# A change to a kernel

A Trainium2 kernel in Tile. Each change is traced through the code before it is run; then its result is given, and at the end why.

## The inputs

From the reference program:

~~~python
D_MODEL = 1024
BATCH = 1
SEQ = 512
DEPTH = 1
N_META = 16
SSM_WIDTH = 1024
SSM_GROUP = 16
SSM_GROUPS = SSM_WIDTH // SSM_GROUP
SSM_STATE = 64
DT_MIN = 1e-3
DT_MAX = 1e-1
HGRN_WIDTH = 1024
HGRN_HEAD_DIM = 128
HGRN_HEADS = HGRN_WIDTH // HGRN_HEAD_DIM
HGRN_CHUNK = 16
D_FF = 2816
CONV_WIDTH = 3
EPS = 1e-6
IN_COLS = SSM_WIDTH + 4 * HGRN_WIDTH + 2 * D_MODEL
GRID_W = 64
N_MEM = 256
HEAD_DIM = 64
NA_HEADS = 6
NA_WIDTH = NA_HEADS * HEAD_DIM
NA_WIN_ROWS = 8
NA_WIN_COLS = 16
RW_HEADS = 6
RW_WIDTH = RW_HEADS * HEAD_DIM
DECAY_LORA = 64
AAA_LORA = 64
GATE_LORA = 128
MEM_HEADS = 4
MEM_WIDTH = MEM_HEADS * HEAD_DIM
N_BRANCH = 3
N_EXPERTS = 16
EC_CAPACITY = 2
EXPERT_FF = 2 * D_MODEL
RMS_EPS = 1e-6
GN_EPS = 64e-5
IN_WIDTHS = (NA_WIDTH, NA_WIDTH, NA_WIDTH, RW_WIDTH, RW_WIDTH, RW_WIDTH, DECAY_LORA, AAA_LORA, GATE_LORA, MEM_WIDTH, D_MODEL, D_MODEL, D_MODEL)
D_IN = sum(IN_WIDTHS)
_drawn_inputs = setup_inputs
def setup_inputs(seed=0):
    out = dict(first_inputs(seed))
    for name, value in second_inputs(seed + 1).items():
        if name != "x":
            out[name + "_2"] = value
    return out
def setup_inputs(seed=0):
    import zlib
    import numpy as np
    out = dict(_drawn_inputs(seed))
    spreads = {}
    factors = {'ssm_lambda_re': 64.0,
     'ssm_b_re': 3.042,
     'ssm_b_im': 3.367,
     'ssm_c_re': 3.165,
     'ssm_c_im': 3.294,
     'hgrn_norm_g': 4.797,
     'ffn_norm_g': 2.764,
     'conv_b': 4.631,
     'norm_mix_g_2': 3.333,
     'norm_mem_g_2': 8.0,
     'na_rpb_2': 32.689,
     'rw_mu_w_2': 25.702,
     'rw_w2_2': 2.913,
     'rw_a0_2': 3.421,
     'rw_k_k_2': 55.52,
     'rw_k_a_2': 5.349,
     'rw_ln_g_2': 44.136,
     'rw_ln_b_2': 58.128,
     'norm_ffn_g_2': 11.905,
     'norm_final_g_2': 7.766}
    for name, (base, spread) in spreads.items():
        noise = np.random.default_rng([zlib.crc32(name.encode()), seed]).standard_normal(out[name].shape)
        drawn = base * np.exp(spread * noise) if base else spread * noise
        out[name] = jnp.asarray(drawn.astype(out[name].dtype))
    for name, factor in factors.items():
        out[name] = (out[name] * factor).astype(out[name].dtype)
    return out
~~~

## The kernel

This version passes the check below. Parts that the changes do not touch are left out, as marked.

~~~python
import math
from contextlib import ExitStack
import numpy as np
import concourse.bass as bass
import concourse.tile as tile
from concourse import mybir
F32 = mybir.dt.float32
F32R = mybir.dt.float32r
BF16 = mybir.dt.bfloat16
I32 = mybir.dt.int32
AF = mybir.ActivationFunctionType
ALU = mybir.AluOpType
AX = mybir.AxisListType
PSUM = bass.MemoryType.PSUM
DRAM = bass.MemoryType.DRAM
D = 1024
L1 = 528
LT = 516
# ... lines 19 to 25 stand in the diff
    def __enter__(self):
        k, tc = self.k, self.k.tc
        self.g = ExitStack()
        k.tp = self.g.enter_context(tc.tile_pool(name="t" + self.name, bufs=1))
        k.acc = self.g.enter_context(tc.tile_pool(name="a" + self.name, bufs=self.na, space=PSUM))
# ... lines 31 to 33 left out
class Kern:
    def __init__(self, tc, ap, ctx):
# ... lines 36 to 42 left out
        self.dr = ctx.enter_context(tc.tile_pool(name="dr", bufs=1, space=DRAM))
    def phase(self, name, acc=2, ps=4):
# ... lines 45 to 47 left out
    def nm(self, s):
        self.n += 1
        return f"{s}_{self.n}"
    def B(self, shape, tag, dt=F32):
        return self.big.tile(shape, dt, tag=tag, name=self.nm(tag))
    def T(self, shape, tag, dt=F32, bufs=1):
        return self.tp.tile(shape, dt, tag=tag, name=self.nm(tag), bufs=max(bufs, TWO.get(tag, 1)))
    def PS(self, shape, tag="ps"):
        return self.ps.tile(shape, F32, tag=tag, name=self.nm(tag))
    def ACC(self):
        return self.acc.tile([128, 2, 512], F32, tag="acc", name=self.nm("acc"))
    def ACC1(self):
        return self.acc.tile([128, 512], F32, tag="acc1", name=self.nm("acc1"))
    def consts(self):
        nc = self.nc
        self.ident = self.B([128, 128], "ident")
# ... lines 64 to 66 left out
        self.pv = self.B([128, PV_W], "pv")
# ... lines 68 to 71 left out
    def split(self, hi, lo, src, eng=None):
# ... lines 73 to 100 left out
    def dense(self, src, z, off=0, width=264):
        w = self.load_w(src, 8)
        acc = self.ACC()
# ... lines 104 to 106 left out
    def sumsq(self, srcs, n, w):
        nc = self.nc
        acc = self.ACC() if n == 2 else self.ACC1().unsqueeze(1)
        nk = len(srcs)
        for k, s in enumerate(srcs):
            sq = self.T([128, self.nw], self.nt[k % 2])
# ... lines 113 to 121 left out
        nc.scalar.activation(out, out, AF.Exp, scale=-0.5)
# ... lines 123 to 126 left out
    def rsqrt_small(self, out, x, t):
        v = self.nc.vector
        ti = t.bitcast(I32)
        oi = out.bitcast(I32)
        v.tensor_scalar(ti, x.bitcast(I32), 1, None, ALU.logical_shift_right)
        v.tensor_scalar(oi, ti, -1, 0x5F3759DF, ALU.mult, ALU.add)
        for _ in range(3):
            v.tensor_tensor(t, out, out, ALU.mult)
            v.scalar_tensor_tensor(t, t, -0.5, x, ALU.mult, ALU.mult)
            v.scalar_tensor_tensor(out, t, 1.5, out, ALU.add, ALU.mult)
    def rstd(self, srcs, n, w):
        ms = self.sumsq(srcs, n, w)
        r = self.T([128, n, w], self.nt[4])
        tmp = self.T([128, n, w], self.nt[5])
# ... lines 141 to 165 left out
    def s5_params(self):
# ... lines 167 to 179 left out
        dt, mag, th, kk, r = t(), t(), t(), t(), t()
# ... lines 181 to 196 left out
        nc.scalar.activation(sh, r, AF.Sin, scale=0.5)
# ... lines 198 to 259 left out
        ps_ = slice(8 * qt, 8 * qt + 8)
# ... lines 261 to 272 left out
        for pr in range(8):
# ... lines 274 to 332 left out
        ps_ = slice(8 * qt, 8 * qt + 8)
# ... lines 334 to 427 left out
    def hgrn_head(self, h, z, yb, alt=None):
        nc = self.nc
        v = nc.vector
        W = self.ap["w_in"]
        def T(tag, shape=(128, 17, 32), dt=F32, bufs=1):
            if alt is not None and tag in alt:
                n = 1
                for d in shape[1:]:
                    n *= d
                x = alt[tag][0:shape[0], 0:n]
                if len(shape) == 3:
                    x = x.rearrange("p (a b) -> p a b", a=shape[1])
                return x
            return self.T(list(shape), tag, dt, bufs)
# ... lines 442 to 448 left out
        nc.scalar.activation(fb, accf, AF.Tanh, scale=0.5)
# ... lines 450 to 457 left out
        nc.scalar.activation(sg, accg, AF.Tanh, scale=0.5)
# ... lines 459 to 464 left out
        cum = T("hcum")
        v.tensor_tensor_scan(flat(cum), flat(self.reset), flat(lf), 0.0, ALU.mult, ALU.add)
        v.tensor_tensor(lf, cum, bc(cum[:, :, 15:16], [128, 17, 32]), ALU.subtract)
        A = T("hA")
        nc.scalar.activation(flat(A), flat(lf), AF.Exp)
        Bm = T("hB")
        nc.scalar.activation(flat(Bm), flat(lf), AF.Exp, scale=-1.0)
# ... lines 472 to 480 left out
        ko = T("hlf")
# ... lines 482 to 488 left out
        PT = self.PT[h % 2]
# ... lines 490 to 492 left out
        pt = self.PS([128, 4, 128])
# ... lines 494 to 496 left out
        pt = self.PS([128, 4, 128])
# ... lines 498 to 526 left out
        ss = T("hss", (128, 5))
# ... lines 528 to 533 left out
        rs = T("hrs", (128, 5))
# ... lines 535 to 538 left out
        on = T("hon", (128, 5, 128))
        v.tensor_tensor(on[:, 0:4], o, bc(rs[:, 0:4].unsqueeze(2), [128, 4, 128]), ALU.mult)
        v.tensor_scalar(on[0:32, 4], om[0:32, 0], rs[0:32, 4:5], None, ALU.mult)
        pt = self.PS([128, 4, 128])
# ... lines 543 to 554 left out
        A = self.ap
# ... lines 556 to 668 left out
    def dense2(self, srcs, z, evac, nk=8):
        for i, src in enumerate(srcs):
            w = self.load_w(src, nk)
            acc = self.ACC1()
            self.mm3(acc, w, z, nk, slice(0, 512))
            evac(i, acc)
# ... lines 675 to 677 left out
        nc.vector.tensor_reduce(m, s, AX.X, ALU.max, negate=True)
        for i in range(n):
            nc.scalar.activation(s[:, i], s[:, i], AF.Exp, bias=m[:, i:i + 1], accum_out=ssum[:, i:i + 1])
    def attn_tail(self, s, n, vt, out):
        nc = self.nc
        pt = self.PS([128, n, 2, 128])
# ... lines 684 to 686 left out
        P = self.T([128, n, 2, 128], "attP", bufs=2)
# ... lines 688 to 691 left out
    def na(self, z, yh, yl):
        nc = self.nc
        v = nc.vector
        W = self.ap["w_in_2"]
        mask = self.T([128, 4, 32], "namask")
# ... lines 697 to 699 left out
        for pr in range(3):
            t = {}
            def ev(i, acc):
                x = self.T([128, 512], ("naq", "nak", "nav")[i])
                t[i] = x
                xv = x.rearrange("p (w r) -> p w r", r=8)
                av = acc.rearrange("p (r w) -> p w r", r=8)
                if i == 0:
                    nc.scalar.activation(xv, av[:, ::-1, ::-1], AF.Copy, scale=0.125)
                else:
                    nc.scalar.copy(xv, av)
# ... lines 711 to 722 left out
            for hh in range(2):
                h = 2 * pr + hh
                p0 = 64 * hh
                bt = self.T([128, 8, 48], "nabt", bufs=2)
                src = self.ap["rpb"][h]
# ... lines 728 to 753 left out
            pv = p.rearrange("p b (w r) -> p (b w) r", r=8)[:, ::-1, ::-1]
# ... lines 755 to 758 left out
    def mem_kv(self):
# ... lines 760 to 768 left out
        W = self.ap["w_mem_kv_2"]
        acc = self.ACC1().rearrange("p (j t) -> p j t", j=2)
# ... lines 771 to 774 left out
        acc = self.ACC1().rearrange("p (j t) -> p j t", j=2)
# ... lines 776 to 786 left out
    def mem_attn(self, z, yh, yl):
        nc = self.nc
        v = nc.vector
        qs = []
        def ev(i, acc):
            x = self.T([128, 512], ("naq", "nak")[i])
            nc.scalar.activation(x, acc, AF.Copy, scale=0.125)
            qs.append(x)
        self.dense2([self.ap["w_in_2"][:, 2560 + 128 * i:2688 + 128 * i] for i in range(2)], z, ev)
        for pr in range(2):
# ... lines 797 to 819 left out
            for b in range(4):
                nc.tensor.transpose(p[:, b], ot[:, b].rearrange("p h d -> p (h d)"), self.ident)
            self.split(yh[:, pr], yl[:, pr], p.rearrange("p b t -> p (b t)"))
    def rw_setup(self, z):
        nc = self.nc
        v = nc.vector
        W = self.ap["w_in_2"]
        prm = self.T([128, 8, 6], "rwprm")
        nc.sync.dma_start(prm, self.ap["rwprm"])
        self.prm = prm
        self.om = self.T([128, 3, 6], "rwom")
        v.tensor_scalar(self.om, prm[:, 0:3], -1.0, 1.0, ALU.mult, ALU.add)
        self.wa0 = self.T([128, 2, 6], "rwwa0")
        v.tensor_scalar(self.wa0, prm[:, 3:5], 0.5, None, ALU.mult)
        self.oka = self.T([128, 6], "rwoka")
        v.tensor_scalar(self.oka, prm[:, 6], -1.0, 1.0, ALU.mult, ALU.add)
        mul = self.T([128, 4], "rwmul")
        nc.sync.dma_start(mul[:, 0:2], self.ap["rwmul"])
        v.tensor_scalar(mul[:, 2:4], mul[:, 0:2], -1.0, 1.0, ALU.mult, ALU.add)
# ... lines 839 to 1101 stand in the diff
        y = self.yacc.rearrange("p a h v -> p (a h) v")
        g2 = self.T([128, 384], "rwwa2")
        nc.sync.dma_start(g2, self.ap["rwg2"])
        sg = self.T([128, 512], "x3")
        def ev(i, acc):
            nc.scalar.activation(sg, acc, AF.Tanh, scale=0.5)
            v.tensor_scalar(sg, sg, 0.5, 0.5, ALU.mult, ALU.add)
        self.dense2([self.ap["w_in_2"][:, 2432:2560]], z, ev)
        mn = self.T([128, 24], "rwmn")
# ... lines 1111 to 1117 stand in the diff
        nc.scalar.activation(sq, y, AF.Square)
        v.tensor_reduce(vr, sq, AX.X, ALU.add)
        v.tensor_scalar(vr, vr, 1.0 / 64, 64e-5, ALU.mult, ALU.add)
        self.rsqrt_small(rs, vr, t)
        v.tensor_tensor(y, y, bc(rs.unsqueeze(2), [128, 24, 64]), ALU.mult)
        for pr in range(3):
            p = self.PS([128, 4, 128])
            for a in range(4):
# ... lines 1126 to 1132 stand in the diff
            self.split(yh[:, pr], yl[:, pr], o)
    def merge_units(self, z, gate, wname, y, nk, tags, first):
        A = self.ap
        v = self.nc.vector
        def unit(j):
            c = slice(128 * j, 128 * j + 128)
            t = self.T([128, 512], tags[j % 2])
            def ev1(i, acc):
                self.nc.scalar.activation(t, acc, AF.Tanh, scale=0.5)
            def ev2(i, acc):
                v.scalar_tensor_tensor(t, t, 1.0, acc, ALU.add, ALU.mult)
                m = self.merged[:, j]
                if first:
                    self.nc.scalar.copy(m, t)
                else:
                    v.tensor_tensor(m, m, t, ALU.add)
            self.dense2([A["w_in_2"][:, gate + 128 * j:gate + 128 * j + 128]], z, ev1)
            self.dense2([A[wname][:, c]], y, ev2, nk)
        return [lambda j=j: unit(j) for j in range(8)]
    def second(self, x):
        nc = self.nc
        mid = ExitStack()
        mp = mid.enter_context(self.tc.tile_pool(name="mid", bufs=1))
        self.nw = 512
        xd = self.dr.tile([1024, 512], F32, name="xd")
        zh = self.B([128, 8, 512], "Z1", F32R)
        zl = self.B([128, 8, 512], "A1", F32R)
# ... lines 1160 to 1166 stand in the diff
            nc.sync.dma_start(xd.rearrange("(k p) t -> p k t", p=128), x)
            self.norm_split(x, "mix_g2", 0, 1, 512, zh, zl)
            self.mem_kv()
            self.na(z, yh, yl)
            self.mem_attn(z, mem_h, mem_l)
        with self.phase("2b", 2, 6):
            self.merged = self.B([128, 8, 512], "Z2")
            fill = self.merge_units(z, 2816, "w_branch_na_2", (yh, yl), 3, ("g0", "g0"), True)
            fill += self.merge_units(z, 4864, "w_branch_mem_2", (mem_h, mem_l), 2, ("g0", "g0"), False)
            def filler(n):
                for _ in range(n):
                    if fill:
# ... lines 1179 to 1190 stand in the diff
            self.rw_out(z, rh, rl)
            for u in self.merge_units(z, 3840, "w_branch_rw_2", (rh, rl), 3, ("g0", "g0"), False):
# ... lines 1193 to 1195 left out
    def tok_rstd(self, x, rs):
        nc = self.nc
        ss = self.T([128, 4], "mss")
        t = self.T([128, 4], "mst")
        for b in range(4):
            j = self.T([128, D], "mjunk")
            nc.scalar.activation(j, x[:, b], AF.Square, accum_out=ss[:, b:b + 1])
        nc.vector.tensor_scalar(ss, ss, 1.0 / D, EPS, ALU.mult, ALU.add)
        self.rsqrt_small(rs, ss, t)
    def moe(self, xd):
        nc = self.nc
        v = nc.vector
        A = self.ap
        with self.phase("2c", 2, 6):
# ... lines 1210 to 1223 left out
            x2 = self.B([128, 4, D], "A1")
            lg = self.PS([16, 512])
            def ev(j, acc):
                xj = self.T([128, 512], "mact", bufs=2)
                v.scalar_tensor_tensor(xj, acc, 0.5, xr[j], ALU.mult, ALU.add)
                pt = self.PS([128, 4, 128])
                for b in range(4):
                    nc.tensor.transpose(pt[:, b], xj[:, 128 * b:128 * b + 128], self.ident)
                nc.scalar.copy(x2[:, :, 128 * j:128 * j + 128], pt)
                nc.tensor.matmul(lg, wr[:, j], xj, start=(j == 0), stop=(j == 7))
# ... lines 1234 to 1239 left out
            rs = self.T([128, 4], "mrs")
# ... lines 1241 to 1264 left out
            ps_ = self.PS([128, 4, 16])
# ... lines 1266 to 1333 left out
        v.tensor_scalar(gt, a, t, 0.0, ALU.is_gt, ALU.add, accum_out=ng)
        v.tensor_scalar(m, a, t, None, ALU.is_ge)
        v.tensor_tensor(eq, m, gt, ALU.subtract)
        one = self.T([128, 512], "ma8")
# ... lines 1338 to 1344 left out
    def experts(self, xe, tv, slot, x2, cst):
        nc = self.nc
        v = nc.vector
        A = self.ap
# ... lines 1349 to 1358 left out
        for e in range(16):
            es = slice(64 * e, 64 * e + 64)
            pb = self.PS([128, 512])
# ... lines 1362 to 1364 left out
            py = self.ACC1()
            for f in range(2):
# ... lines 1367 to 1381 left out
                pt = self.PS([128, 4, 128])
# ... lines 1383 to 1404 left out
PV_W = 0
# ... lines 1406 to 1416 left out
def layout(I):
    I = {k: np.asarray(v) for k, v in I.items()}
# ... lines 1419 to 1421 left out
    pv = np.zeros((128, PV_W), f)
# ... lines 1423 to 1444 left out
    ld = np.repeat(I["ssm_log_dt"][0].reshape(32, 2).T[:, None], 64, 1).reshape(128, 32)
# ... lines 1446 to 1454 left out
    sd = np.zeros((32, 64, 16), f)
    d = I["ssm_d"][0].reshape(64, 16)
    for hh in range(16):
        sd[16 + hh, :, hh] = d[:, hh]
    o["sdd"] = sd.reshape(32, 1024)
    for n in ("w_in", "ssm_w_glu", "w_ssm_proj", "w_hgrn_proj", "w_out", "w_up", "w_down"):
        o[n] = np.ascontiguousarray(I[n][0])
    for n in ("w_in", "w_mem_kv", "w_branch_na", "w_branch_rw", "w_branch_mem", "w_out"):
        o[n + "_2"] = np.ascontiguousarray(I[n + "_2"][0])
# ... lines 1464 to 1466 left out
    mu = I["rw_mu_rkv_2"][0]
    one = lambda n: I["rw_" + n + "_2"][0]
    o["rwprm"] = np.ascontiguousarray(np.stack(
        [dk(mu[:, i]) for i in range(3)] + [dk(one("w0")), dk(one("a0")), dk(one("k_k")), dk(one("k_a")), dk(one("r_k").reshape(384))], 1))
    o["rwmul"] = np.ascontiguousarray(np.concatenate([one("mu_w"), one("mu_a")], 1).T)
    o["rwwa2"] = np.ascontiguousarray(np.concatenate([one("w2").transpose(1, 0, 2), one("a2").transpose(1, 0, 2)], 0))
    o["rwg2"] = np.ascontiguousarray(one("g2"))
    i64 = np.arange(64)
# ... lines 1475 to 1493 stand in the diff
    o["rpb"] = np.ascontiguousarray(np.stack([rp[:, :, i:i + 48] for i in range(16)], 1))
    w = np.arange(64)
    cs = np.clip(w - 8, 0, 48)
    mk = np.zeros((4, 16, 8, 32), f)
    for b in range(4):
        col = 63 - (16 * b + np.arange(16))
        key = (32, 24, 8, 0)[b] + np.arange(32)
        ok = (key[None, :] >= cs[col][:, None]) & (key[None, :] < cs[col][:, None] + 16)
        mk[b] = np.where(ok, 0.0, -1e30)[:, None]
    o["namask"] = np.ascontiguousarray(mk.reshape(4, 128, 32).transpose(1, 0, 2))
    s = np.arange(32)
    o["cmask"] = np.tile((s[:, None] <= s[None, :]).astype(np.int32), (4, 1))
    o["w_router_2"] = np.ascontiguousarray(I["w_router_2"][0])
    o["ffn_g2"] = np.ascontiguousarray(I["norm_ffn_g_2"].reshape(1, 1024))
    o["final_g2"] = np.ascontiguousarray(I["norm_final_g_2"].reshape(1, 1024))
    for n in ("gate", "up", "down"):
        o[f"w_exp_{n}_2"] = I[f"w_exp_{n}_2"][0]
    p = np.arange(128)
    o["moec"] = np.concatenate([
# ... lines 1513 to 1528 left out
~~~

## The check

Each version is built for the chip and then run in the instruction-level simulator with its race detector on. The run must end, and the outputs must be finite and agree with the reference within bounds. A version can fail by a data race, a semaphore race, a deadlock, NaN or inf, wrong values, a read of memory that it has not written, or a refusal by the build. The simulator fills memory that was never written with NaN and refuses most reads of bytes that still belong to an earlier tile. Tile gives a tile its slot at its first write; tiles of one tag take their slots in the order in which the code first writes them, while other ready work may be reordered; a deadlock over slots is found when the kernel is built. The race detector takes semaphore waits and drains, with what follows from them, as order. Queue order serves between TensorE's matmuls and transposes, except in the row-tile case below; on another engine it does not order a compute instruction's write after an earlier compute instruction's read, whatever the distance. It also counts as data races, when nothing orders them, two engines on one PSUM bank and 32-partition quadrant, reads included; two matmuls from different row tiles of one tiling mode into one bank and quadrant; and two Pool instructions in which different Q7 cores both read or both write the same 16 partitions, the cores being counted from each operand's start partition. A wait on an engine's compute instruction covers its earlier compute instructions. Most reads of SBUF or PSUM bytes last written under another tensor's name are refused, padding included.

## Change 1, to the kernel above

~~~diff
--- before.py
+++ after.py
@@ -19,7 +19,7 @@
 EPS = 1e-6
 def bc(ap, shape):
     return ap.to_broadcast(shape)
-TWO = {"rwr": 2, "rwk": 2}
+TWO = {}
 class _Phase:
     def __init__(self, k, name, acc, ps):
         self.k, self.name, self.na, self.np = k, name, acc, ps
@@ -839,263 +839,263 @@
         wa2 = self.T([128, 2, 384], "rwwa2")
         nc.sync.dma_start(wa2, self.ap["rwwa2"])
         self.wa2 = wa2
-        self.rwm = self.T([128, 5, 64], "rwmask")
+        self.rwm = self.T([128, 4, 64], "rwmask")
         nc.sync.dma_start(self.rwm, self.ap["rwmask"])
-        self.fold = self.T([128, 64], "rwfold")
-        nc.sync.dma_start(self.fold, self.ap["fold"])
         self.bd = self.T([128, 128], "rwbd")
         nc.sync.dma_start(self.bd, self.ap["bd64"])
-        self.sel = self.T([128, 2, 4], "rwsel")
-        nc.sync.dma_start(self.sel, self.ap["rwsel"])
         self.rwreset = self.T([128, 8, 64], "rwreset", BF16)
         nc.gpsimd.memset(self.rwreset, 1.0)
-        nc.gpsimd.memset(self.rwreset[0:64, :, 0:1], 0.0)
-        nc.gpsimd.memset(self.rwreset[64:128, :, 63:64], 0.0)
+        nc.gpsimd.memset(self.rwreset[:, :, 0:1], 0.0)
         sl = self.B([128, 4096], "A5")
         self.lm = [sl[:, 0:512], sl[:, 512:1024]]
         self.yacc = sl[:, 1024:2560].rearrange("p (a h v) -> p a h v", a=4, h=6)
         self.bonus = sl[:, 2560:4096].rearrange("p (a t) -> p a t", a=3)
-        lat = self.T([128, 512], "x0")
-        self.dense2([W[:, 2304:2432]], z, lambda i, acc: nc.scalar.copy(lat, acc))
+        lat = [self.T([128, 512], "x0", bufs=2), self.T([128, 512], "x0", bufs=2)]
+        def ev(i, acc):
+            nc.scalar.copy(lat[0], acc)
+            nc.scalar.copy(lat[1], acc[:, ::-1])
+        self.dense2([W[:, 2304:2432]], z, ev)
         for d in range(2):
             o = self.lm[d]
-            v.tensor_scalar(o, lat, mul[:, 2 + d:3 + d], None, ALU.mult)
-            dst, src = (slice(1, 512), slice(0, 511)) if d == 0 else (slice(0, 511), slice(1, 512))
-            v.scalar_tensor_tensor(o[:, dst], lat[:, src], mul[:, d:d + 1], o[:, dst], ALU.mult, ALU.add)
+            v.tensor_scalar(o, lat[d], mul[:, 2 + d:3 + d], None, ALU.mult)
+            v.scalar_tensor_tensor(o[:, 1:], lat[d][:, :-1], mul[:, d:d + 1], o[:, 1:], ALU.mult, ALU.add)
             nc.scalar.activation(o[0:64], o[0:64], AF.Tanh)
         t = self.B([128, 4096], "A2")
-        self.rwA = t[:, 0:2048].rearrange("p (h c t) -> p h c t", h=2, c=8)
-        self.rwB = t[:, 2048:4096].rearrange("p (h c t) -> p h c t", h=2, c=8)
-        t = self.B([128, 4096], "A3")
-        self.rwQ = t[:, 0:2048].rearrange("p (d u t) -> p d u t", d=2, u=16)
-        self.rwX = t[:, 2048:4096].rearrange("p (d u t) -> p d u t", d=2, u=16)
-        self.rwW = self.B([128, 4, 1024], "A4")
-        self.selT = self.rwW[64:68, 3, 512:768].rearrange("p (h m) -> p h m", h=2)
-        nc.sync.dma_start(self.selT, self.ap["rwselT"])
-    def rw_prep(self, pr, z):
-        nc = self.nc
-        v = nc.vector
-        g = nc.gpsimd
+        self.rwA = t[:, 0:2048].rearrange("p (b c t) -> p b c t", b=2, c=8)
+        self.rwB = t[:, 2048:4096].rearrange("p (b c t) -> p b c t", b=2, c=8)
+        self.rwQ, self.rwX = [], []
+        for n in ("A3", "A4"):
+            t = self.B([128, 4096], n)
+            self.rwQ.append(t[:, 0:3072].rearrange("p (d c t) -> p d c t", d=2, c=8))
+            self.rwX.append(t[:, 3072:4096].rearrange("p (d c t) -> p d c t", d=2, c=8))
+        zt = self.T([128, 520], "x2")
+        nc.gpsimd.memset(zt, 0.0)
+        self.rwdm = []
+        for i in range(2):
+            m = self.dr.tile([66560], F32, name=self.nm("rwdm"))
+            ds = [self.dr.tile([66560], F32, name=self.nm("rwdd")) for _ in range(2)]
+            for x in ds:
+                nc.gpsimd.dma_start(x.rearrange("(p f) -> p f", p=128), zt)
+            self.rwdm.append((m, ds))
+    def rw_mix(self, pr, z):
+        nc = self.nc
+        v = nc.vector
         W = self.ap["w_in_2"]
-        AR, BK = self.rwA, self.rwB
-        vch = self.T([128, 2, 512], "rwv")
-        mixed = {}
+        out = [[None] * 3, [None] * 3]
         def ev(i, acc):
             for hh in range(2):
                 h = 2 * pr + hh
-                xx = self.T([128, 512], "x0")
-                for d in range(2):
-                    nc.scalar.copy(xx[64 * d:64 * d + 64], acc[64 * hh:64 * hh + 64])
-                o = vch[:, hh] if i == 2 else self.T([128, 512], ("rwr", "rwk")[i], bufs=2)
+                xx = self.T([128, 512], "x0", bufs=2)
+                a = acc[64 * hh:64 * hh + 64]
+                nc.scalar.copy(xx[0:64], a)
+                nc.scalar.copy(xx[64:128], a[:, ::-1])
+                o = self.T([128, 512], ("rwr", "rwk", "rwv")[i], bufs=2)
                 v.tensor_scalar(o, xx, self.om[:, i, h:h + 1], None, ALU.mult)
-                mu = self.prm[:, i, h:h + 1]
-                v.scalar_tensor_tensor(o[0:64, 1:], xx[0:64, :-1], mu[0:64], o[0:64, 1:], ALU.mult, ALU.add)
-                v.scalar_tensor_tensor(o[64:, :-1], xx[64:, 1:], mu[64:], o[64:, :-1], ALU.mult, ALU.add)
-                mixed[i, hh] = o
+                v.scalar_tensor_tensor(o[:, 1:], xx[:, :-1], self.prm[:, i, h:h + 1], o[:, 1:], ALU.mult, ALU.add)
+                out[hh][i] = o
         self.dense2([W[:, 1152 + 384 * i + 128 * pr:1280 + 384 * i + 128 * pr] for i in range(3)], z, ev)
-        kks = []
-        ss = self.PS([128, 512])
-        for hh in range(2):
-            h = 2 * pr + hh
-            kk = self.T([128, 512], "rwkk", bufs=2)
-            v.tensor_scalar(kk, mixed[1, hh], self.prm[:, 5, h:h + 1], None, ALU.mult)
-            sq = self.T([128, 512], ("x2", "x3")[hh])
-            nc.scalar.activation(sq, kk, AF.Square)
-            nc.tensor.matmul(ss[0:4], self.sel[:, hh], sq, start=(hh == 0), stop=(hh == 1))
-            kks.append(kk)
-        s4 = self.T([4, 512], "x4")
-        rs = self.rwW[64:68, 3, 0:512]
-        t4 = self.T([4, 512], "x5")
-        v.tensor_scalar(s4, ss[0:4], 1e-24, None, ALU.max)
-        self.rsqrt_small(rs, s4, t4)
-        pc = self.T([128, 2, 8], "rwpc", bufs=2)
-        for hh in range(2):
-            h = 2 * pr + hh
-            kk, r, k = kks[hh], mixed[0, hh], mixed[1, hh]
-            pw = self.PS([128, 512])
-            pa = self.PS([128, 512])
+        return out
+    def rw_elem(self, h, r, k, vch):
+        nc = self.nc
+        v = nc.vector
+        g = nc.gpsimd
+        AR, BK = self.rwA[:, h % 2], self.rwB[:, h % 2]
+        ch = lambda t: t.rearrange("p (c t) -> p c t", c=8)
+        kk = self.T([128, 512], "rwkk")
+        v.tensor_scalar(kk, k, self.prm[:, 5, h:h + 1], None, ALU.mult)
+        sq = self.T([128, 512], "x2")
+        nc.scalar.activation(sq, kk, AF.Square)
+        pn = self.PS([128, 4, 2])
+        for b in range(4):
+            nc.tensor.matmul(pn[:, b], sq[:, 128 * b:128 * b + 128], self.bd[:, 0:128:64], start=True, stop=True)
+        s8 = self.T([128, 3, 8], "rws8")
+        v.tensor_scalar(s8[:, 0], pn.rearrange("p b d -> p (b d)"), 1e-24, None, ALU.max)
+        self.rsqrt_small(s8[:, 1], s8[:, 0], s8[:, 2])
+        bcs = self.PS([128, 512])
+        for b in range(4):
             for d in range(2):
-                c = slice(64 * h, 64 * h + 64)
-                nc.tensor.matmul(pw[64 * d:64 * d + 64], self.wa2[0:64, d, c], self.lm[d][0:64], start=True, stop=True)
-                nc.tensor.matmul(pa[64 * d:64 * d + 64], self.wa2[64:128, d, c], self.lm[d][64:128], start=True, stop=True)
-            ld = self.T([128, 512], "x2")
-            nc.scalar.activation(ld, pw, AF.Tanh, scale=0.5, bias=self.wa0[:, 0, h:h + 1])
-            av = self.T([128, 512], "x3")
-            nc.scalar.activation(av, pa, AF.Tanh, scale=0.5, bias=self.wa0[:, 1, h:h + 1])
-            w = -0.5 * math.exp(-0.5)
-            v.tensor_scalar(ld, ld, w, w, ALU.mult, ALU.add)
-            v.tensor_scalar(av, av, 0.5, 0.5, ALU.mult, ALU.add)
-            cum = self.T([128, 512], "x4")
-            rst = self.rwreset.rearrange("p c t -> p (c t)")
-            v.tensor_tensor_scan(cum[0:64], rst[0:64], ld[0:64], 0.0, ALU.mult, ALU.add)
-            v.tensor_tensor_scan(cum[64:128, ::-1], rst[64:128, ::-1], ld[64:128, ::-1], 0.0, ALU.mult, ALU.add)
-            g.tensor_tensor(ld, cum, ld, ALU.subtract)
-            P = self.T([128, 8, 64], "x5")
-            nc.scalar.activation(P.rearrange("p c t -> p (c t)"), cum, AF.Exp)
-            iP = self.T([128, 8, 64], "x6")
-            nc.scalar.activation(iP.rearrange("p c t -> p (c t)"), cum, AF.Exp, scale=-1.0)
-            nc.scalar.activation(ld, ld, AF.Exp)
-            v.tensor_copy(pc[0:64, hh], P[0:64, :, 63])
-            v.tensor_copy(pc[64:128, hh], P[64:128, :, 0])
-            bcs = self.PS([128, 512])
-            nc.tensor.matmul(bcs, self.selT[:, hh], rs, start=True, stop=True)
-            v.tensor_tensor(kk, kk, bcs, ALU.mult)
-            v.scalar_tensor_tensor(
-                AR[:, hh, :, 0:64], kk.rearrange("p (c t) -> p c t", c=8), -1.0,
-                ld.rearrange("p (c t) -> p c t", c=8), ALU.mult, ALU.mult)
-            v.tensor_tensor(AR[:, hh, :, 64:128], r.rearrange("p (c t) -> p c t", c=8), P, ALU.mult)
-            v.tensor_tensor(kk, kk, av, ALU.mult)
-            v.tensor_scalar(av, av, self.prm[:, 6, h:h + 1], self.oka[:, h:h + 1], ALU.mult, ALU.add)
-            v.tensor_tensor(k, k, av, ALU.mult)
-            for d in range(2):
-                q = slice(64 * d, 64 * d + 64)
-                ko, bo = (0, 64) if d == 0 else (64, 0)
-                v.tensor_tensor(BK[q, hh, :, ko:ko + 64], k[q].rearrange("p (c t) -> p c t", c=8), iP[q], ALU.mult)
-                v.tensor_tensor(BK[q, hh, :, bo:bo + 64], kk[q].rearrange("p (c t) -> p c t", c=8), iP[q], ALU.mult)
-            rk = self.T([128, 512], "x4")
-            g.tensor_tensor(rk, r, k, ALU.mult)
-            bdr = self.T([128, 128], "rwbdr")
-            g.tensor_tensor(bdr, self.bd, bc(self.prm[:, 7, h:h + 1], [128, 128]), ALU.mult)
-            pb = self.PS([128, 512])
-            nc.tensor.matmul(pb, bdr, rk, start=True, stop=True)
-            v.tensor_tensor(rk, pb, vch[:, hh], ALU.mult)
-            pf = self.PS([128, 512])
-            nc.tensor.matmul(pf[64 * hh:64 * hh + 64], self.fold, rk, start=True, stop=True)
-            nc.scalar.copy(self.bonus[64 * hh:64 * hh + 64, pr], pf[64 * hh:64 * hh + 64])
-        X = self.rwX
-        for i in range(2):
-            pt = self.PS([128, 8, 64])
-            for u in range(8):
-                c, hh = 4 * i + u // 2, u % 2
-                for d in range(2):
-                    q = slice(64 * d, 64 * d + 64)
-                    nc.tensor.matmul(pt[q, u], vch[q, hh, 64 * c:64 * c + 64], self.ident[q, q], start=True, stop=True)
-            for d in range(2):
-                q = slice(64 * d, 64 * d + 64)
-                nc.scalar.copy(X[q, d, 8 * i:8 * i + 8], pt[q])
-        return pc
-    def rw_inverse(self, pr):
-        nc = self.nc
-        v = nc.vector
-        AR, BK, Q = self.rwA, self.rwB, self.rwQ
-        Wt, M = (self.rwW[:, i].rearrange("p (u t) -> p u t", u=16) for i in range(2))
+                nc.tensor.matmul(
+                    bcs[64 * d:64 * d + 64, 128 * b:128 * b + 128], bc(s8[:, 1, 2 * b + d:2 * b + d + 1], [128, 64]),
+                    self.ident, start=True, stop=True)
+        pw = self.PS([128, 512])
+        pa = self.PS([128, 512])
+        c = slice(64 * h, 64 * h + 64)
+        for d in range(2):
+            nc.tensor.matmul(pw[64 * d:64 * d + 64], self.wa2[0:64, d, c], self.lm[d][0:64], start=True, stop=True)
+        for d in range(2):
+            nc.tensor.matmul(pa[64 * d:64 * d + 64], self.wa2[64:128, d, c], self.lm[d][64:128], start=True, stop=True)
+        ld = self.T([128, 512], "x2")
+        nc.scalar.activation(ld, pw, AF.Tanh, scale=0.5, bias=self.wa0[:, 0, h:h + 1])
+        av = self.T([128, 512], "x3")
+        nc.scalar.activation(av, pa, AF.Tanh, scale=0.5, bias=self.wa0[:, 1, h:h + 1])
+        w = -0.5 * math.exp(-0.5)
+        v.tensor_scalar(ld, ld, w, w, ALU.mult, ALU.add)
+        v.tensor_scalar(av, av, 0.5, 0.5, ALU.mult, ALU.add)
+        cum = self.T([128, 512], "x4")
+        v.tensor_tensor_scan(cum, self.rwreset.rearrange("p c t -> p (c t)"), ld, 0.0, ALU.mult, ALU.add)
+        g.tensor_tensor(ld, cum, ld, ALU.subtract)
+        P = AR[:, :, 64:128]
+        nc.scalar.activation(P, ch(cum), AF.Exp)
+        nc.scalar.activation(BK[:, :, 0:64], ch(cum), AF.Exp, scale=-1.0)
+        nc.scalar.copy(BK[:, :, 64:128], BK[:, :, 0:64])
+        nc.scalar.activation(AR[:, :, 0:64], ch(ld), AF.Exp)
+        pc = self.T([128, 8], "rwpc", bufs=2)
+        v.tensor_copy(pc, P[:, :, 63])
+        v.tensor_tensor(kk, kk, bcs, ALU.mult)
+        v.scalar_tensor_tensor(AR[:, :, 0:64], ch(kk), -1.0, AR[:, :, 0:64], ALU.mult, ALU.mult)
+        v.tensor_tensor(P, ch(r), P, ALU.mult)
+        v.tensor_tensor(kk, kk, av, ALU.mult)
+        v.tensor_scalar(av, av, self.prm[:, 6, h:h + 1], self.oka[:, h:h + 1], ALU.mult, ALU.add)
+        v.tensor_tensor(k, k, av, ALU.mult)
         for d in range(2):
             q = slice(64 * d, 64 * d + 64)
-            for i in range(2):
-                p = self.PS([128, 8, 64])
-                for u in range(8):
-                    c, hh = 4 * i + u // 2, u % 2
-                    nc.tensor.matmul(p[:, u], BK[q, hh, c], AR[q, hh, c, 0:64], start=True, stop=True)
-                v.tensor_tensor(Q[:, d, 8 * i:8 * i + 8], p, bc(self.rwm[:, d].unsqueeze(1), [128, 8, 64]), ALU.mult)
+            for x, o in ((k, 64 * d), (kk, 64 - 64 * d)):
+                y = BK[q, :, o:o + 64]
+                v.tensor_tensor(y, ch(x)[q], y, ALU.mult)
+        pr, hh = h // 2, h % 2
+        rk = self.T([128, 512], "x4")
+        g.tensor_tensor(rk, r, k, ALU.mult)
+        bdr = self.T([128, 128], "rwbdr")
+        g.tensor_tensor(bdr, self.bd, bc(self.prm[:, 7, h:h + 1], [128, 128]), ALU.mult)
+        pb = self.PS([128, 512])
+        nc.tensor.matmul(pb, bdr, rk, start=True, stop=True)
+        v.tensor_tensor(rk[0:64], pb[0:64], vch[0:64], ALU.mult)
+        v.tensor_tensor(rk[64:128, ::-1], pb[64:128], vch[64:128], ALU.mult)
+        pf = self.PS([128, 512])
+        nc.tensor.matmul(pf[64 * hh:64 * hh + 64], self.rwm[:, 3], rk, start=True, stop=True)
+        nc.scalar.copy(self.bonus[64 * hh:64 * hh + 64, pr], pf[64 * hh:64 * hh + 64])
+        return pc
+    def rw_head(self, h, vch, pc):
+        nc = self.nc
+        v = nc.vector
+        g = nc.gpsimd
+        AR, BK, QQ, X = self.rwA[:, h % 2], self.rwB[:, h % 2], self.rwQ[h % 2], self.rwX[h % 2]
+        qs = (slice(0, 64), slice(64, 128))
+        os = (qs[1], qs[0])
+        I2 = [self.ident[q, q] for q in qs]
+        m = self.rwm
+        def mask(i, n=4):
+            return bc(m[:, i].unsqueeze(1), [128, n, 64])
+        pM = self.PS([128, 8, 64])
+        for c in range(8):
+            for d in range(2):
+                b = 64 - 64 * d
+                nc.tensor.matmul(pM[os[d], c], AR[qs[d], c, 0:64], BK[qs[d], c, b:b + 64], start=True, stop=True)
+        Md = self.T([128, 8, 64], "m1")
+        nc.scalar.copy(Md, pM)
+        Bm = self.T([128, 8, 64], "m2")
+        v.tensor_tensor(Bm, pM, mask(2, 8), ALU.mult)
+        dm, (dD, dT) = self.rwdm[h % 2]
+        def full(t, d):
+            return t.rearrange("(c d r) -> d c r", c=8, d=2)[d, :, 0:4096].rearrange("c (t s) -> t c s", t=64)
+        def diag(t):
+            return bass.AP(tensor=t.tensor, offset=t.offset, ap=[[1040, 64], [64, 16], [1, 16]])
+        for d in range(2):
+            nc.scalar.dma_start(full(dm, d), Md[os[d]])
+        A = self.T([64, 16, 16], "rwb0")
+        g.dma_start(A, diag(dm))
+        IT = self.T([64, 16, 16], "rwb1")
+        g.memset(IT, 0.0)
+        g.memset(IT.rearrange("p a b -> p (a b)")[:, 0:256:17], 1.0)
         for i in range(2):
+            ps_ = [self.PS([128, 4, 128]), self.PS([128, 4, 128])]
+            for c in range(4):
+                for d in range(2):
+                    nc.tensor.matmul(ps_[d][:, c], BK[qs[d], 4 * i + c], AR[qs[d], 4 * i + c], start=True, stop=True)
+            cs = slice(4 * i, 4 * i + 4)
+            v.tensor_tensor(
+                QQ[:, 0, cs, 0:128].rearrange("p c (a t) -> p c a t", a=2), ps_[0].rearrange("p c (a t) -> p c a t", a=2),
+                bc(m[:, 0:2].unsqueeze(1), [128, 4, 2, 64]), ALU.mult)
+            v.tensor_tensor(QQ[:, 1, cs, 0:64], ps_[1][:, :, 0:64], mask(0), ALU.mult)
+            v.tensor_tensor(QQ[:, 1, cs, 127:63:-1], ps_[1][:, :, 64:128], mask(1), ALU.mult)
+        pv = self.PS([128, 8, 64])
+        for c in range(8):
             for d in range(2):
-                q = slice(64 * d, 64 * d + 64)
-                bp = 64 - 64 * d
-                o = slice(bp, bp + 64)
-                p = self.PS([128, 8, 64])
-                for u in range(8):
-                    c, hh = 4 * i + u // 2, u % 2
-                    nc.tensor.matmul(p[o, u], AR[q, hh, c, 0:64], BK[q, hh, c, bp:bp + 64], start=True, stop=True)
-                v.tensor_tensor(M[o, 8 * i:8 * i + 8], p[o], bc(self.rwm[o, 4].unsqueeze(1), [64, 8, 64]), ALU.mult)
-        ms = self.dr.tile([2, 2, 16, 32, 32], F32, name=self.nm("rwms"))
+                nc.tensor.matmul(pv[qs[d], c], vch[qs[d], 64 * c:64 * c + 64], I2[d], start=True, stop=True)
         for d in range(2):
-            bp = 64 - 64 * d
-            for k in range(2):
-                r = slice(bp + 32 * k, bp + 32 * k + 32)
-                src = M[r, :, 32 * k:32 * k + 32] if d == 0 else Q[r, 1, :, 32 * k:32 * k + 32]
-                nc.scalar.dma_start(ms[k, d].rearrange("u t s -> t u s"), src)
-        A = self.rwW[0:64, 2].rearrange("p (a b) -> p a b", a=32)
-        nc.scalar.dma_start(A, ms.rearrange("k d u t s -> (k d u) t s"))
-        IT = self.rwW[0:64, 3].rearrange("p (a b) -> p a b", a=32)
-        nc.gpsimd.memset(IT, 0.0)
-        nc.gpsimd.memset(IT.rearrange("p a b -> p (a b)")[:, 0:1024:33], 1.0)
-        tmp = self.rwW[64:128, 2]
-        for t in range(1, 32):
+            nc.scalar.copy(X[qs[d], d], pv[qs[d]])
+        for d in range(2):
+            p = self.PS([128, 8, 64])
+            for c in range(8):
+                nc.tensor.transpose(p[:, c], BK[qs[d], c], I2[d])
+            nc.scalar.copy(QQ[:, d, :, 128:192], p)
+        R = BK
+        for i in range(2):
+            p = self.PS([128, 4, 128])
+            for c in range(4):
+                for d in range(2):
+                    nc.tensor.matmul(p[os[d], c, 64:128], AR[qs[d], 4 * i + c, 0:64], I2[d], start=True, stop=True)
+            for c in range(4):
+                for d in range(2):
+                    nc.tensor.matmul(
+                        p[os[d], c, 0:64], QQ[qs[d], d, 4 * i + c, 0:64], X[qs[d], d, 4 * i + c], start=True, stop=True)
+            nc.scalar.copy(R[:, 4 * i:4 * i + 4], p)
+        tmp = self.T([64, 15 * 15], "rwb2")
+        for t in range(1, 16):
             x = tmp[:, 0:t * t].rearrange("p (j s) -> p j s", j=t)
             v.tensor_tensor(x, bc(A[:, t, 0:t].unsqueeze(1), [64, t, t]), IT[:, 0:t, 0:t], ALU.mult)
             v.tensor_reduce(IT[:, 0:t, t], x, AX.X, ALU.add)
-        iv = A
-        v.tensor_copy(iv.rearrange("p a b -> p b a"), IT)
-        is_ = self.dr.tile([2, 2, 2, 16, 32, 32], F32, name=self.nm("rwis"))
-        nc.scalar.dma_start(is_[0].rearrange("k d u t s -> (k d u) (t s)"), iv.rearrange("p a b -> p (a b)"))
-        nc.scalar.dma_start(is_[1].rearrange("k d u t s -> (k d u) (t s)"), IT.rearrange("p a b -> p (a b)"))
-        T = self.T([128, 16, 32], "x5")
-        nc.gpsimd.memset(Wt[96:128, :, 0:32], 0.0)
-        nc.gpsimd.memset(Wt[0:32, :, 32:64], 0.0)
+        v.tensor_copy(A.rearrange("p a b -> p b a"), IT)
+        g.dma_start(diag(dT), IT)
+        g.dma_start(diag(dD), A)
+        Dm = self.T([128, 8, 64], "m3")
+        DT = self.T([128, 8, 64], "m4")
         for d in range(2):
-            bp = 64 - 64 * d
-            for k in range(2):
-                r = slice(bp + 32 * k, bp + 32 * k + 32)
-                nc.scalar.dma_start(Wt[r, :, 32 * k:32 * k + 32], is_[1 - d, k, d].rearrange("u t s -> t u s"))
-                nc.scalar.dma_start(T[r], is_[d, k, d].rearrange("u t s -> t u s"))
-        x = self.T([128, 16, 32], "x6")
-        p = self.PS([128, 16, 32])
-        for u in range(16):
-            nc.tensor.matmul(p[64:96, u], M[96:128, u, 0:32], Wt[96:128, u, 32:64], start=True, stop=True, tile_position=(96, 64))
-            nc.tensor.matmul(p[32:64, u], M[0:32, u, 32:64], Wt[0:32, u, 0:32], start=True, stop=True, tile_position=(0, 32))
-        nc.scalar.copy(x[64:96], p[64:96])
-        nc.scalar.copy(x[32:64], p[32:64])
-        p = self.PS([128, 16, 32])
-        for u in range(16):
-            nc.tensor.matmul(p[64:96, u], T[64:96, u], x[64:96, u], start=True, stop=True, tile_position=(64, 64))
-            nc.tensor.matmul(p[32:64, u], T[32:64, u], x[32:64, u], start=True, stop=True, tile_position=(32, 32))
-        nc.scalar.copy(Wt[64:96, :, 32:64], p[64:96])
-        nc.scalar.copy(Wt[32:64, :, 0:32], p[32:64])
-    def rw_chain(self, pr, pc):
-        nc = self.nc
-        v = nc.vector
-        AR, BK, Q, X = self.rwA, self.rwB, self.rwQ, self.rwX
-        Wt = self.rwW[:, 0].rearrange("p (u t) -> p u t", u=16)
-        H = [None, None]
-        for i in range(8):
+            g.dma_start(DT[os[d]], full(dT, d))
+        for d in range(2):
+            g.dma_start(Dm[os[d]], full(dD, d))
+        def stage(lhsT, rhs):
+            p = self.PS([128, 8, 64])
+            for c in range(8):
+                for d in range(2):
+                    nc.tensor.matmul(p[os[d], c], lhsT[os[d], c], rhs[os[d], c], start=True, stop=True)
+            return p
+        XT = self.T([128, 8, 64], "m5")
+        nc.scalar.copy(XT, stage(Bm, DT))
+        S1 = self.T([128, 8, 64], "m6")
+        v.tensor_tensor(S1, stage(XT, Dm), Dm, ALU.add)
+        S2 = self.T([128, 8, 64], "m2")
+        v.tensor_tensor(S2, stage(XT, S1), Dm, ALU.add)
+        WT = self.T([128, 8, 64], "m1")
+        v.tensor_tensor(WT, stage(S2, XT), DT, ALU.add)
+        G1 = self.T([128, 8, 64], "m3")
+        for i in range(2):
+            p = self.PS([128, 4, 128])
+            for c in range(4):
+                for d in range(2):
+                    nc.tensor.matmul(p[os[d], c], WT[os[d], 4 * i + c], R[os[d], 4 * i + c], start=True, stop=True)
+            cs = slice(4 * i, 4 * i + 4)
+            v.tensor_copy(G1[:, cs], p[:, :, 64:128])
             for d in range(2):
-                c = i if d == 0 else 7 - i
-                q = slice(64 * d, 64 * d + 64)
-                bp = 64 - 64 * d
-                o = slice(bp, bp + 64)
-                us = slice(2 * c, 2 * c + 2)
-                p = self.PS([128, 4, 2, 64])
-                for hh in range(2):
-                    if H[d] is not None:
-                        nc.tensor.matmul(p[o, 0, hh], AR[q, hh, c, 0:64], H[d][q, hh], start=True, stop=False)
-                    nc.tensor.matmul(p[o, 0, hh], Q[q, d, 2 * c + hh], X[q, d, 2 * c + hh], start=(H[d] is None), stop=True)
-                rs = self.T([128, 2, 64], f"rwrh{d}", bufs=2)
-                nc.scalar.copy(rs[o], p[o, 0])
-                p2 = self.PS([128, 4, 2, 64])
-                for hh in range(2):
-                    nc.tensor.matmul(p2[o, 0, hh], Wt[o, 2 * c + hh], rs[o, hh], start=True, stop=True)
-                nc.scalar.copy(X[o, d, us], p2[o, 0])
-                pq = self.PS([128, 4, 2, 64])
-                for hh in range(2):
-                    nc.tensor.matmul(pq[:, 0, hh], BK[q, hh, c], AR[q, hh, c, 64:128], start=True, stop=True)
-                    nc.tensor.transpose(pq[:, 1, hh], BK[q, hh, c], self.ident[q, q])
-                qr = self.T([128, 2, 64], f"rwqr{d}", bufs=2)
-                v.tensor_tensor(qr, pq[:, 0], bc(self.rwm[:, 2 + d].unsqueeze(1), [128, 2, 64]), ALU.mult)
-                bt = self.T([128, 2, 64], f"rwbt{d}", bufs=2)
-                nc.scalar.copy(bt, pq[:, 1])
-                yo = slice(64 * (c % 2), 64 * (c % 2) + 64)
-                py = self.PS([128, 4, 2, 64])
-                for hh in range(2):
-                    nc.tensor.matmul(py[yo, 0, hh], qr[:, hh], X[:, d, 2 * c + hh], start=True, stop=(H[d] is None))
-                    if H[d] is not None:
-                        nc.tensor.matmul(py[yo, 0, hh], AR[q, hh, c, 64:128], H[d][q, hh], start=False, stop=True)
-                ya = self.yacc[yo, c // 2, 2 * pr:2 * pr + 2]
-                if i < 4:
-                    v.tensor_copy(ya, py[yo, 0])
-                else:
-                    v.tensor_tensor(ya, py[yo, 0], ya, ALU.add)
-                if i < 7:
-                    ph = self.PS([128, 4, 2, 64])
-                    for hh in range(2):
-                        nc.tensor.matmul(ph[q, 0, hh], bt[:, hh], X[:, d, 2 * c + hh], start=True, stop=True)
-                    h2 = self.T([128, 2, 64], f"rwh{d}", bufs=2)
-                    pcb = bc(pc[q, :, c].unsqueeze(2), [64, 2, 64])
-                    if H[d] is None:
-                        v.tensor_tensor(h2[q], ph[q, 0], pcb, ALU.mult)
-                    else:
-                        v.tensor_tensor(h2[q], ph[q, 0], H[d][q], ALU.add)
-                        v.tensor_tensor(h2[q], h2[q], pcb, ALU.mult)
-                    H[d] = h2
+                nc.scalar.copy(X[os[d], d, cs], p[os[d], :, 0:64])
+        Ph = self.T([128, 8, 64], "m5")
+        for i in range(2):
+            p = self.PS([128, 4, 128])
+            for c in range(4):
+                for d in range(2):
+                    nc.tensor.matmul(p[qs[d], c], G1[os[d], 4 * i + c], QQ[os[d], d, 4 * i + c, 64:192], start=True, stop=True)
+            cs = slice(4 * i, 4 * i + 4)
+            v.tensor_tensor(Ph[:, cs], p[:, :, 64:128], mask(3), ALU.add)
+            v.tensor_tensor(AR[0:64, cs, 0:64], p[0:64, :, 0:64], AR[0:64, cs, 64:128], ALU.add)
+            v.tensor_tensor(AR[64:128, cs, 0:64], p[64:128, :, 0:64], AR[64:128, cs, 127:63:-1], ALU.add)
+        H = self.T([128, 8, 64], "m6")
+        for i in range(7):
+            p = self.PS([128, 64])
+            for d in range(2):
+                nc.tensor.matmul(p[qs[d]], QQ[:, d, i, 128:192], X[:, d, i], start=True, stop=(i == 0))
+                if i:
+                    nc.tensor.matmul(p[qs[d]], Ph[qs[d], i], H[qs[d], i], start=False, stop=True)
+            nc.scalar.activation(H[:, i + 1], p, AF.Copy, scale=pc[:, i:i + 1])
+        p = self.PS([128, 4, 64])
+        for c in range(8):
+            y = p[64 * (c % 2):64 * (c % 2) + 64, c // 2]
+            n = 0
+            for d in range(2):
+                i = c if d == 0 else 7 - c
+                nc.tensor.matmul(y, QQ[:, d, i, 64:128], X[:, d, i], start=(d == 0), stop=(d == 1 and i == 0))
+                if i:
+                    nc.tensor.matmul(y, AR[qs[d], i, 0:64], H[qs[d], i], start=False, stop=(d == 1))
+        nc.scalar.copy(self.yacc[:, :, h], p)
     def rw_out(self, z, yh, yl):
         nc = self.nc
         v = nc.vector
@@ -1111,7 +1111,7 @@
         vr = self.T([128, 24], "rwvr")
         t = self.T([128, 24], "rwvt")
         rs = self.T([128, 24], "rwvs")
-        sq = self.rwA.rearrange("p h c t -> p (h c t)")[:, 0:1536].rearrange("p (a v) -> p a v", v=64)
+        sq = self.rwA.rearrange("p b c t -> p (b c t)")[:, 0:1536].rearrange("p (a v) -> p a v", v=64)
         v.tensor_reduce(mn, y, AX.X, ALU.add)
         v.tensor_scalar(mn, mn, 1.0 / 64, None, ALU.mult)
         v.tensor_tensor(y, y, bc(mn.unsqueeze(2), [128, 24, 64]), ALU.subtract)
@@ -1126,7 +1126,7 @@
                 nc.tensor.transpose(p[:, a], self.yacc[:, a, 2 * pr:2 * pr + 2].rearrange("p h v -> p (h v)"), self.ident)
             pg = self.PS([128, 512])
             nc.tensor.matmul(pg, g2[:, 128 * pr:128 * pr + 128], sg, start=True, stop=True)
-            o = self.T([128, 512], ("x0", "x2")[pr % 2])
+            o = self.T([128, 512], ("x4", "x2")[pr % 2])
             v.tensor_scalar(o, p.rearrange("p a t -> p (a t)"), self.pvc("rw_ln_g", pr), self.pvc("rw_ln_b", pr), ALU.mult, ALU.add)
             v.tensor_tensor(o, o, self.bonus[:, pr], ALU.add)
             v.tensor_tensor(o, o, pg, ALU.mult)
@@ -1160,7 +1160,7 @@
         z = (zh, zl)
         a6r = self.B([128, 4096], "A6", F32R)
         yh, yl = (a6r[:, 1536 * i:1536 * i + 1536].rearrange("p (k t) -> p k t", k=3) for i in range(2))
-        mem_h = mp.tile([128, 2, 512], F32R, tag="memh", name="memh")
+        mem_h = a6r[:, 3072:4096].rearrange("p (k t) -> p k t", k=2)
         mem_l = mp.tile([128, 2, 512], F32R, tag="meml", name="meml")
         with self.phase("2a", 2, 6):
             self.nt = ("n0", "n1", "n2", "n3", "n4", "n5", "n6")
@@ -1179,12 +1179,13 @@
                         fill.pop(0)()
             self.rw_setup(z)
             for pr in range(3):
-                pc = self.rw_prep(pr, z)
-                filler(2)
-                self.rw_inverse(pr)
-                filler(2)
-                self.rw_chain(pr, pc)
-                filler(2)
+                mixed = self.rw_mix(pr, z)
+                for hh in range(2):
+                    h = 2 * pr + hh
+                    pc = self.rw_elem(h, *mixed[hh])
+                    filler(1)
+                    self.rw_head(h, mixed[hh][2], pc)
+                    filler(2)
             b6 = self.B([128, 4096], "A6", F32R)
             rh, rl = (b6[:, 1536 * i:1536 * i + 1536].rearrange("p (k t) -> p k t", k=3) for i in range(2))
             filler(99)
@@ -1475,19 +1476,12 @@
     up = (i64[:, None] < i64[None, :]).astype(f)
     eye = np.eye(64, dtype=f)
     dup = lambda x: np.concatenate([x, x], 0)
-    o["rwmask"] = np.ascontiguousarray(np.stack(
-        [dup(up), dup(up.T), dup(up + eye), dup(up.T + eye), np.concatenate([up, up.T], 0)], 1))
+    blk = (i64[:, None] // 16 > i64[None, :] // 16).astype(f)
+    o["rwmask"] = np.ascontiguousarray(np.stack([dup(up), dup(up + eye), dup(blk), dup(eye)], 1))
     bd = np.zeros((128, 128), f)
     bd[:64, :64] = 1
     bd[64:, 64:] = 1
     o["bd64"] = bd
-    sel = np.zeros((128, 2, 4), f)
-    for d in range(2):
-        for hh in range(2):
-            sel[64 * d:64 * d + 64, hh, 2 * d + hh] = 1
-    o["rwsel"] = sel
-    o["rwselT"] = np.ascontiguousarray(sel.transpose(2, 1, 0))
-    o["fold"] = dup(eye)
     o["memT"] = np.ascontiguousarray(I["mem_2"][0].T)
     rp = np.zeros((6, 15, 64), f)
     rp[:, :, 16:47] = I["na_rpb_2"][0]
~~~

### Trace

1. Hunks in order.
- `TWO = {}`: no tag gets a forced second buffer.
- `rw_setup`: `rwm` becomes [128,4,64]; `fold`, `sel`, `selT` go; `lat` is two "x0" tiles (bufs=2), one reversed; `rwA`/`rwB` are indexed by head parity; `rwQ`/`rwX` share A3, A4; DRAM tiles `rwdm` ×2 and `rwdd` ×4 of 66560 floats, the latter zero-filled from `zt` ("x2").
- `rw_mix`: tags "x0", "rwr", "rwk", "rwv", bufs=2.
- `rw_elem`: PSUM `pn`, `bcs`, `pw`, `pa`, `pb`, `pf`; tags rwkk, x2, x3, x4, rws8, rwpc, rwbdr.
- `rw_head`: PSUM `pM`, `ps_`, `pv`, stage tiles, chain tiles; tags m1 to m6, rwb0 to rwb2; DRAM views `full` and `diag`.
- `rw_out`: view renamed, tag "x0" becomes "x4".
- `second`: `mem_h` moves into `a6r[:, 3072:4096]`; loop order changes.
- `layout`: four masks, `rwsel` and `fold` go.

2. `rw_setup`. `zt` is [128,520] and 128·520 = 66560, so each `rwdd` is fully written. Every printed "x0" tile now has bufs=2, and `rw_out` no longer uses that tag. `lat[0]` and `lat[1]` are live together in two slots. `dm` is not zero-filled; step 6 takes that up.

3. `rw_mix` slots. Each of rwr, rwk, rwv gets two tiles per pair (hh = 0, 1) with two slots. Pair pr+1's first "rwv" write needs head 2·pr's `vch` released. Its last read is the `pv` matmuls in `rw_head`, which do not depend on the next pair. No cycle forms.

4. `rw_elem` PSUM.
- `pn`: `sq[:, 128b:128b+128]` has K=128 partitions; `bd[:, 0:128:64]` gives N=2. All four matmuls use the full array, one row tile.
- `bcs`: lhsT is a [128,64] broadcast, K=128; outputs `bcs[0:64]` and `bcs[64:128]` are different column tiles, disjoint quadrants. The Trainium skill does not say whether a zero-step stationary operand is accepted, so this is an open build risk.
- `pw`: both matmuls read partitions 0:64 and write quadrants 0-1 and 2-3. `pa`: both read 64:128, in a separate tile and bank.
- Live PSUM: `bcs`, `pw`, `pa`, at most four with `pn`, under six slots.
- `pf[64*hh:...]` uses `rwm[:, 3]` = dup(eye), [128,64], which equals the removed `fold`.

5. `rw_head`, first matmuls. The Trainium skill (PSUM — Partial Sum Buffer) states that different row tiles may not access one bank at the same time, and measured it for one bank × quadrant; the check counts the same case. Each tile is tested for two row tiles on one quadrant.
- `pM`: d=0 reads rows 0:64 and writes partitions 64:128; d=1 reads rows 64:128 and writes 0:64. Quadrants are disjoint.
- `ps_[d]`: output is all 128 partitions, one tile per d, so each bank sees one row tile.
- `pv[qs[d]]`: rows and quadrants both follow d.
- Transposes: one `p` per d.
- `R` stage: `p[os[d], c, 64:128]` and `p[os[d], c, 0:64]` both read `qs[d]`; a quadrant sees one row tile only.
- `stage` and the `WT` loop: `os[d]` in, `os[d]` out. `Ph` loop: `os[d]` in, `qs[d]` out. Disjoint again.
`pM` is read by `nc.scalar.copy(Md, pM)` and by `v.tensor_tensor(Bm, pM, ...)`; Tile serializes two engines on one bank within a tensor, which closes that pair and the like pair on `p` in the `WT` loop.

6. DRAM views. `full(t, d)` splits 66560 into 16 blocks of 4160 and uses the first 4096 of each. `diag` addresses p·1040 + a·64 + b, p < 64, a, b < 16. Block = p // 4; inside it, k = p % 4 gives k·1040 = k·(16·64+16), the k-th 16×16 diagonal block. p=0: 0 to 975. p=3: 3120 + 960 + 15 = 4095. p=63: 15·4160 + 4095 = 66495, below 66560. So `g.dma_start(A, diag(dm))` reads only bytes written by `full(dm, d)`, and the pad 4096 to 4159 stays unread. `dD` and `dT` are zero off the diagonal, as `full` reads need. The hand-built AP carries `t.tensor`; whether the builder tracks it like a slice is not printed.

7. First reads. `X[qs[d], d]` comes from `pv`; `X[os[d], d, cs]` from the `WT` loop, before the chain reads `X[:, d, i]`. `QQ[:, d]` columns 0:64, 64:128 and 128:192 are all written for both i. `H[:, 0]` is never written, and `if i:` skips both reads of it. `H[:, 7]` is written at i=6. Tags: `S2` takes m2 after `Bm` is read for `XT`; `WT` takes m1 after `Md` is stored; `G1` takes m3 after `Dm`; `Ph` takes m5 after `XT`; `H` takes m6 after `S1`. Each earlier tile is finished by work upstream of the new write.

8. Chain loop. `p[qs[d]]` gets a K=128 matmul, then `Ph[qs[d], i]` with K=64. For one d the quadrants see one full-array matmul and one 64-row tile; these differ in tiling mode, and the other d writes other quadrants. `start=True` for d=1 clears bits only on quadrants 2-3.

9. Output loop. `p = self.PS([128, 4, 64])` is 1 KiB per partition, one bank. `y = p[64*(c%2):..., c//2]` does not depend on d.
- c=0, partitions 0:64: d=0, i=0: K=128 only. d=1, i=7: K=128, then `AR[64:128, 7, 0:64]` × `H[64:128, 7]`, row tile 64, column tile 0.
- c=1, partitions 64:128: d=0, i=1: K=128, then `AR[0:64, 1]` × `H[0:64, 1]`, row tile 0, column tile 64. d=1, i=6: K=128, then `AR[64:128, 6]` × `H[64:128, 6]`, row tile 64, column tile 64.
- c=2, partitions 0:64: row tile 0 at i=2, row tile 64 at i=5.
- c=7: row tile 0 at i=7; d=1 has i=0, none, though c=1, 3, 5 wrote these quadrants from row tile 64.
Is there order between the two K=64, M=64 matmuls of c=1? Both have the same 64×64 tiling, come from different row tiles, and write the same bank, quadrants 2-3, the same columns. Between them stands only a TensorE K=128 matmul, with no other engine and no wait. Tile gives two TensorE instructions queue order only, and the check does not accept queue order across row tiles. The removed `rw_chain` allocated a fresh `py` per d, with a VectorE add into `yacc`, and that separation is gone. The pair is unordered, first at h=0.

10. Remaining places. `mem_h` at columns 3072:4096 does not overlap `yh`/`yl` (0:3072). `filler` runs 3 × 2 × 3 = 18 units for 16 queued, so all readers of `a6r` are traced before `b6` takes tag A6. Space: additions are m1 to m6 (12 KiB), a second x0 (2 KiB), rwb tiles (about 3 KiB); removals are x5, x6, one rwkk, `memh` (10 KiB) and small chain tiles. The total cannot be formed from the printed lines, so a refusal for space stays possible. `yacc[:, :, h]` is written whole for each of the six heads.

11. Weighing. The row-tile conflict of step 9 is present on every schedule, at the end of the first `rw_head`, before any output is compared. Build risks (broadcast lhsT, reversed operands, space) would come earlier but no printed line shows a violation. The intervening full-array matmul might be counted as order, which leaves a small chance of a pass. The forecast is a data race on the PSUM bank of the output loop.

Verdict before the run: it fails with a data race (chance of passing: 14 in 100).

### Result

The version failed with a data race.

~~~text
PsumBankConflict: PSUM bank conflict (core 0): PE WRITE(ps_2447_15073) and the earlier PE WRITE(ps_2447_15073) both use PSUM bank 5, partitions 64-95, and nothing orders them: the earlier instruction is PE instruction #9170 and engine PE is only synchronized with PE instructions through #9165. PSUM collision: two Tensor Engine matmuls from different row tiles (stationary operands at SBUF partitions 0 and 64, tiling mode 64x64) write the same PSUM bank quadrant (partitions 64-127 and 64-127) without ordering. The PE array runs different row tiles of one tiling mode concurrently; on trn2 this is NRT error 1004 (PSUM_COLLISION) at 4 or more fp32 columns per matmul and silently wrong sums at 1-2 columns.
Prior Instruction I-15078 :  PE Matmult out=[dt.float32@ps_2447_15073_set+16384:[[256, 64], [1, 64]]] in=[dt.float32@m6_2439_15032_set+64:[[512, 64], [1, 64]], dt.float32@A2_2338_14445_set+128:[[4096, 64], [1, 64]]] start_tensor_calc=False stop_tensor_calc=False tile_size=(64, 64) tile_position=(0, 64) 
Current Instruction I-15080 :  PE Matmult out=[dt.float32@ps_2447_15073_set+16384:[[256, 64], [1, 64]]] in=[dt.float32@m6_2439_15032_set+33152:[[512, 64], [1, 64]], dt.float32@A2_2338_14445_set+262912:[[4096, 64], [1, 64]]] start_tensor_calc=False stop_tensor_calc=True tile_size=(64, 64) tile_position=(64, 64) 
~~~

## Trying a fix

Step 9 found this fault: `ps_2447_15073` is its shared output tile `p`; I-15078 and I-15080, tile positions (0, 64) and (64, 64), are the d=0 and d=1 `AR` × `H` matmuls of c=1, at i=1 and i=6. Each direction needs its own bank.

~~~diff
--- before.py
+++ after.py
@@ -1087,14 +1087,17 @@
                     nc.tensor.matmul(p[qs[d]], Ph[qs[d], i], H[qs[d], i], start=False, stop=True)
             nc.scalar.activation(H[:, i + 1], p, AF.Copy, scale=pc[:, i:i + 1])
-        p = self.PS([128, 4, 64])
-        for c in range(8):
-            y = p[64 * (c % 2):64 * (c % 2) + 64, c // 2]
-            n = 0
-            for d in range(2):
+        ya = self.yacc[:, :, h]
+        for d in range(2):
+            p = self.PS([128, 4, 64])
+            for c in range(8):
+                y = p[64 * (c % 2):64 * (c % 2) + 64, c // 2]
                 i = c if d == 0 else 7 - c
-                nc.tensor.matmul(y, QQ[:, d, i, 64:128], X[:, d, i], start=(d == 0), stop=(d == 1 and i == 0))
+                nc.tensor.matmul(y, QQ[:, d, i, 64:128], X[:, d, i], start=True, stop=(i == 0))
                 if i:
-                    nc.tensor.matmul(y, AR[qs[d], i, 0:64], H[qs[d], i], start=False, stop=(d == 1))
-        nc.scalar.copy(self.yacc[:, :, h], p)
+                    nc.tensor.matmul(y, AR[qs[d], i, 0:64], H[qs[d], i], start=False, stop=True)
+            if d == 0:
+                nc.scalar.copy(ya, p)
+            else:
+                v.tensor_tensor(ya, p, ya, ALU.add)
     def rw_out(self, z, yh, yl):
         nc = self.nc
~~~

With one `p` per direction, the K=64 matmuls of each bank come only from row tile 0 or only from row tile 64. Every group starts and ends before the next in its quadrant, and the VectorE add has a single PSUM input. One more tile per head passes through the six ps slots, without a cycle. The remaining risk is a hidden fault: later heads reuse the DRAM tiles through `diag`, and no output has yet been compared. Chance of passing: 72 in 100.

The patched version passed the check.

The patched version passed: one `p` per direction removes the fault of the output loop, and the later heads and the outputs hold too; it was not run on a chip. This cures the fault. It gives up accumulating both directions in one PSUM tile: each head takes a second tile and a VectorE add. "Each direction needs its own bank" is too strong, since a wait between the row tiles would also give order. The printed lines show no other such place.

## Why change 1 failed

The rule is in the check and the message: queue order does not order matmuls from different row tiles of one tiling mode on one bank and quadrant. The old `rw_chain` was protected by a fresh `py` per direction.

The Trainium skill (PSUM — Partial Sum Buffer) reports error 1004 for such writes at 4 or more columns, and these have 64; whether the matmul between them prevents overlap on a chip was not tested.

The trace in hindsight. The forecast was right. Step 9 decided it and holds.

Steps 8 and 11 call the K=128 matmuls of these loops full-array, but their stationary operands, such as `QQ[:, d, i, 64:128]`, have 64 columns, so they use 128 rows and 64 columns; the verdict does not turn on this.

The runs settle the doubts of steps 4, 6, 10 and 11. The build accepted the broadcast lhsT, the reversed operands and the space, and the patched version passed with the `full` and `diag` views as they were. The intervening 128-row matmul did not count as order. Step 6's remark on tracking concerned the builder, whose code is not printed, and step 10's space total rested on lines left out. The chain loop of step 8 ran without a report and stands unchanged in the patched version.

To carry over. When a change makes two matmuls of fewer than 128 rows write one PSUM bank, accumulating or not, list for each the start partition of its operands and the quadrants it writes. In the check, two row tiles of one tiling mode on the same bank and quadrant have no order from the TensorE queue, even with a 128-row matmul between them.
